# A change to a kernel

A Trainium2 kernel in raw Bass. Each change is traced through the code before it is run; then its result is given, and at the end why.

## The inputs

From the reference program:

~~~python
D_MODEL = 1024
BATCH = 1
SEQ = 256
DEPTH = 1
HEAD_DIM = 64
BLOCK_Q = 128
N_SB_HEADS = 4
DIL_PATTERNS = ((128, 1), (512, 4), (2048, 16))
N_DIL_GROUPS = len(DIL_PATTERNS)
N_DIL_HEADS = 4
N_FOX_HEADS = 4
N_DIFF_HEADS = 4
DIFF_QK_DIM = HEAD_DIM // 2
N_BRANCH = 4
BRANCH_WIDTH = 4 * HEAD_DIM
D_FF = 4 * D_MODEL
RMS_EPS = 1e-6
N_ALIBI = N_DIL_GROUPS * N_DIL_HEADS + N_DIFF_HEADS
SB_W = N_SB_HEADS * HEAD_DIM
DIL_W = N_DIL_GROUPS * N_DIL_HEADS * HEAD_DIM
FOX_W = N_FOX_HEADS * HEAD_DIM
DIFF_QK_W = N_DIFF_HEADS * 2 * DIFF_QK_DIM
DIFF_V_W = N_DIFF_HEADS * HEAD_DIM
GATE_W = N_BRANCH * D_MODEL
SPLIT_SIZES = (SB_W,) * 3 + (DIL_W,) * 3 + (FOX_W,) * 3 + (N_FOX_HEADS,) + (DIFF_QK_W, DIFF_QK_W, DIFF_V_W) + (GATE_W,)
D_IN = sum(SPLIT_SIZES)
SPLIT_OFFSETS = tuple(sum(SPLIT_SIZES[:i + 1]) for i in range(len(SPLIT_SIZES) - 1))
D_MIX = D_MODEL
ATTN_WIDTH = D_MIX // 2
CONV_WIDTH = D_MIX - ATTN_WIDTH
N_HEADS = 8
CONV_KERNEL = 31
MOBA_BLOCK = 256
def setup_inputs(seed=0):
    out = dict(first_inputs(seed))
    for name, value in second_inputs(seed + 1).items():
        if name != "x":
            out[name + "_2"] = value
    return out
def setup_inputs(seed=0):
    import zlib
    import numpy as np
    out = dict(_drawn_inputs(seed))
    spreads = {}
    factors = {'lambda_k1': 2.991,
     'lambda_q2': 5.798,
     'lambda_k2': 5.549,
     'norm1_g_2': 5.032,
     'glu_b_2': 5.659,
     'q_norm_g_2': 8.0,
     'k_norm_g_2': 8.0,
     'dw_b_2': 10.284,
     'conv_ln_g_2': 18.052,
     'conv_ln_b_2': 20.333,
     'norm2_g_2': 3.906}
    for name, (base, spread) in spreads.items():
        noise = np.random.default_rng([zlib.crc32(name.encode()), seed]).standard_normal(out[name].shape)
        drawn = base * np.exp(spread * noise) if base else spread * noise
        out[name] = __import__('jax').numpy.asarray(drawn.astype(out[name].dtype))
    for name, factor in factors.items():
        out[name] = (out[name] * factor).astype(out[name].dtype)
    return out
~~~

## The kernel

This version passes the check below. Parts that the changes do not touch are left out, as marked.

~~~python
import concourse.bass as bass
from concourse import mybir
from contextlib import ExitStack
F32 = mybir.dt.float32
F32R = mybir.dt.float32r
ALU = mybir.AluOpType
ACT = mybir.ActivationFunctionType
AX = mybir.AxisListType
D = 1024
S = 256
EPS = 1e-6
DFF1 = 4096
DFF2 = 2816
NRAW = 4
NSPL = 3
# ... lines 16 to 53 left out
QP = [(c, col, dst, sc) for c in range(10) for col, kind, dst, sc in PAIRS[c] if kind == "qk"]
VP = {4: (10, 11, 12, 13), 6: (14, 15, 16, 17), 8: (18, 19, 20, 21), 10: (22, 22, 23, 23), 16: (29, 30, 32, 33),
      18: (34, 35, 36, 37), 20: (41, 42, 43, 44), 22: (45, 46, 47, 48)}
CH2 = [(2048, 512), (1536, 512), (0, 512), (512, 512), (1024, 512)]
HC2 = [4, 4, 4, 4, 4, 2]
# ... lines 59 to 66 stand in the diff
    kind, h, q = TASKS[n]
    return (3 if kind == "dil" else 1) * (q + 1)
def timetable1():
    bg = {s: [] for s in range(72)}
    for i, (c, col, dst, sc) in enumerate(QP):
        first = i == 0 or QP[i - 1][0] != c
        s = 4 * c + (4 if first else 6 if c == 6 else 5) if c < 8 else 43 if first else 45
# ... lines 74 to 85 left out
    for n, a in enumerate(starts):
        kind, h, q = TASKS[n]
# ... lines 88 to 110 left out
def timetable2():
# ... lines 112 to 116 left out
    bg[9] += [("ut", 1), ("ug", 1), ("ph", 0)]
    bg[10] += [("ph", 1)]
    for i, (a, b, c) in enumerate(((11, 13, 14), (12, 14, 15), (15, 17, 18), (16, 18, 19))):
# ... lines 120 to 126 stand in the diff
        bg[s].sort(key=lambda x: rank.get(x[0], 2))
    return bg
class Gate:
# ... lines 130 to 132 left out
    def wait_ge(self, sem, v):
        if v > self.had.get(sem.num, 0):
            self.e.wait_ge(sem, v)
            self.had[sem.num] = v
# ... lines 137 to 139 left out
def build(nc, ctx, x_d, w_in, w_br, w_out, w_up, w_dn, w_in2, w_out2, w_g2, w_u2, w_gu, w_d2, par_d, par2_d, cst_d, tw_d, out_d):
    def sb(name, shape, dt=F32, c=ctx):
        return c.enter_context(nc.sbuf_tensor(name, shape, dt))
# ... lines 143 to 145 left out
    whi = sb("whi", [128, NSPL, 2048], F32R)
    wlo = sb("wlo", [128, NSPL, 2048], F32R)
    xr = sb("xr", [128, 2, D])
    Ahi = sb("Ahi", [128, 8, S], F32R)
    Alo = sb("Alo", [128, 8, S], F32R)
# ... lines 151 to 158 left out
    with ExitStack() as r2:
# ... lines 160 to 163 left out
        r1 = ExitStack()
# ... lines 165 to 186 left out
        g2 = ExitStack()
        par2 = sb("par2", [128, 1024 + 128 + 256], c=g2)
        ch = sb("ch", [128, 2, 288], c=g2)
        hp = sb("hp", [128, 4, 144], c=g2)
# ... lines 191 to 198 stand in the diff
    TT = ctx.enter_context(nc.psum_tensor("TT", [128, 1024], F32))
    OO = ctx.enter_context(nc.psum_tensor("OO", [128, 512], F32))
    bank = {0: b[0][:], 1: b[1][:], 2: b[2][:], 3: SS[:, 0:512], 4: SS[:, 512:1024],
            5: TT[:, 0:512], 6: TT[:, 512:1024], 7: OO[:]}
    def sem(name):
        return ctx.enter_context(nc.semaphore(name))
    d_raw = [sem(f"d_raw{i}") for i in range(NRAW)]
    d_piece = [sem(f"d_piece{i}") for i in range(4 * NPC)]
    d_x00, d_x01, d_x1, d_par, d_cst, d_cs1, d_par2, d_tw, d_tw3, d_hp, d_out = [
        sem(n) for n in ("d_x00", "d_x01", "d_x1", "d_par", "d_cst", "d_cs1", "d_par2", "d_tw", "d_tw3", "d_hp",
                         "d_out")]
    s_mm, s_xt, s_tp = sem("s_mm"), sem("s_xt"), sem("s_tp")
    s_sz, s_sc, s_spv = sem("s_sb_scores"), sem("s_sb_sums"), sem("s_sb_pv")
    s_z, s_t, s_o, s_fc = sem("s_scores"), sem("s_pturn"), sem("s_pv"), sem("s_fsum")
    s_ut, s_rt, s_cp = sem("s_uturn"), sem("s_rturn"), sem("s_convpe")
    s_az, s_at, s_ap, s_l1, s_l2 = sem("s_a_scores"), sem("s_a_turn"), sem("s_a_pv"), sem("s_ln1"), sem("s_ln2")
    s_hi, s_xh, s_ev, s_sq = sem("s_whi"), sem("s_xhi"), sem("s_evac"), sem("s_squares")
    s_lx, s_tpa, s_sl, s_sx = sem("s_lamexp"), sem("s_pair_act"), sem("s_sb_ln"), sem("s_sb_exp")
# ... lines 217 to 223 stand in the diff
        sem(n) for n in ("s_flogit", "s_pair_dve", "s_sb_mask", "s_sb_soft", "s_sb_sub", "s_sb_out")]
    s_zf, s_m, s_cb, s_w, s_fm, s_fq, s_nl = [
        sem(n) for n in ("s_bias", "s_max", "s_combine", "s_write", "s_fmin", "s_fcum", "s_nlf")]
    s_dn, s_gm, s_mix, s_res, s_rr, s_ra = [
        sem(n) for n in ("s_diffnorm", "s_gated", "s_mixed", "s_resid", "s_ropetab", "s_roped")]
    s_ug, s_rv, s_am, s_al, s_ca, s_cf, s_lv = [
        sem(n) for n in ("s_glu", "s_r4", "s_a_max", "s_a_recip", "s_convdve", "s_convfin", "s_lnnorm")]
    s_hv, s_vt, s_r1s = sem("s_hturn"), sem("s_pair_turn"), sem("s_rootscaled")
    s_dve = sem("s_dve_step")
    s_rs, s_pm, s_pg, s_pad, s_qz = [sem(n) for n in ("s_rsqrt", "s_mixadd", "s_gfin", "s_pad", "s_qzero")]
    s_pool = sem("s_pool_step")
# ... lines 235 to 237 left out
    ident = cst[:, 0:128]
    g_mix = cst[:, 128:136]
    maskF = cst[:, 136:392]
# ... lines 241 to 249 left out
    units = []
    def add_unit(src, k0, kn, c0, n):
        v = src[k0 * 128:(k0 + kn) * 128, c0:c0 + n].rearrange("(k p) n -> p k n", p=128)
        units.append((v, kn, n))
        return len(units) - 1
    groups = {}
    unit_of = {}
    def group(i, *tag):
        unit_of[tag] = i
# ... lines 259 to 265 stand in the diff
        for n in range(4):
            for t in range(2):
                group(u[n // 2], "br", hf, n, t)
    def plan_out(name, src):
# ... lines 270 to 273 left out
        for n, t in PLAIN:
            group(u[1][n], name, 1, n, t)
    def plan_down(name, src, j, kn):
        if kn == 4:
# ... lines 278 to 287 left out
        for ui, t in PLAIN:
# ... lines 289 to 297 left out
        for ui, t in PLAIN:
# ... lines 299 to 309 left out
    nu = len(units)
    free_at = {}
    for tag, i in unit_of.items():
        free_at[i] = groups[tag] + 1
    turn = groups["wo", 1, 0, 0]
    split_after = {}
    for i in range(NPC + 1, nu):
        g = free_at[i - 2] - 1
        if g >= turn:
            g = free_at[i - NSPL]
        assert g not in split_after, (g, i)
        split_after[g] = i
    HALF = [4 * (i + 1) if i < NPC else 4 * NPC + i - NPC + 1 for i in range(nu)]
    def landed(i):
        return d_raw[i % NRAW], 16 * (i // NRAW + (1 if i % NRAW >= NPC else 0))
    def done(*tag):
        return groups[tag] + 1
    X = {}
    for key in [("A", t, h) for t in range(2) for h in range(2)] + [("B", t, h) for h in range(2) for t in range(2)] \
# ... lines 329 to 332 left out
        X[key] = len(X)
    HV = {("H", j): i for i, j in enumerate(range(1, 7))}
    HV.update({("G", j): 6 + i for i, j in enumerate(range(6))})
    XT = {key: i for i, key in enumerate(k for k in X if not (k[0] == "Y" and k[2]) and k[:2] not in HV)}
    XG = {key: i for i, key in enumerate(k for k in X if k[0] in ("A", "N1", "N2", "N3"))}
    RS = {key: i for i, key in enumerate(["r1", "d0", "d1", "r2", "r3", "r4", "q0", "q1", "q2", "q3", "l0", "l1", "r5"])}
# ... lines 339 to 357 left out
    rp8, rpv, rpr = [stat(8) for _ in range(4)], [stat(8) for _ in range(4)], [stat(8) for _ in range(4)]
# ... lines 359 to 365 left out
    BG1, BG2 = timetable1(), timetable2()
# ... lines 367 to 390 left out
    def rope_buf(i):
        rt = (PT2, S2)[i % 2].rearrange("p a b -> p (a b)")
        return rt[:, 0:512], rt[:, 512:1024]
# ... lines 394 to 419 left out
    def _(e):
        w = Gate(e)
        def load(i):
            v, kn, n = units[i]
# ... lines 424 to 428 left out
        def load_piece(i, k):
            v, kn, n = units[i]
# ... lines 431 to 467 left out
    def _(e):
        w = Gate(e)
        gone = {}
        def clear(bk):
            if bk in gone:
                w.wait_ge(*gone[bk])
# ... lines 474 to 477 left out
        def turn_x(key, src, n=4):
            bk = xbank[key]
            clear(bk)
            turn4(bank[bk], src, n).then_inc(s_xt, 1)
            gone[bk] = (s_xg, XG[key] + 1) if key in XG else (s_xl, X[key] + 1)
        count = [0]
        def product(tag, hi, lo, k0, t, bank_of, first, last, kr=None, at=None, cols=None):
# ... lines 485 to 487 left out
            v, kn, n = units[i]
# ... lines 489 to 533 left out
        def sz(h):
# ... lines 535 to 539 left out
            Z = bank[bk]
# ... lines 541 to 564 left out
        def z(n):
            kind, h, qb = TASKS[n]
# ... lines 567 to 583 left out
            Z = bank[bk]
# ... lines 585 to 619 left out
        def pv(n):
            kind, h, qb = TASKS[n]
            kn = qb + 1
# ... lines 623 to 625 left out
            else:
                w.wait_ge(s_ev, 16 if kind == "fox" else 20)
# ... lines 628 to 657 left out
        def stages1(s):
            for name, i in BG1[s]:
# ... lines 660 to 671 left out
                elif name == "pv":
                    pv(i)
                elif name == "fc":
# ... lines 675 to 730 stand in the diff
            for n in range(4):
                for t in range(2):
                    g = 8 * hf + 2 * n + t
                    bk = BR[g % 6]
                    w.wait_ge(s_xl, X["B", t, n // 2] + 1)
                    clear(bk)
# ... lines 737 to 742 left out
        def turn_res(name, t, n):
            key = (name, t, n)
            base = {"N1": 0, "N2": 4, "N3": 8}[name]
            w.wait_ge(s_res, base + ORD.index((t, n)) + 1)
            turn_x(key, xr[:, t, 512 * n:512 * n + 512])
        for n in range(2):
            for t in range(2):
                bk = W_ACC[t, n]
                w.wait_ge(s_xl, X["M", t, 0] + 1)
# ... lines 752 to 757 left out
        for k, (t, n) in enumerate(ORD):
            bk = W_ACC[t, n]
            w.wait_ge(s_xl, X["M", t, 1] + 1)
# ... lines 761 to 764 left out
        def up(name, j, src, hi, lo, tail=None):
            for q, (ui, t) in enumerate(PLAIN):
                bk = 1 + t
                if src:
                    w.wait_ge(s_xl, X[src, t, ui] + 1)
# ... lines 770 to 774 left out
        def down(name, j, key, last, tail=None):
            hi, lo = hhi[:, j % 2], hlo[:, j % 2]
            for k, (n, t) in enumerate(PLAIN):
                bk = W_ACC[t, n]
                w.wait_ge(s_xl, X[key, j, t] + 1)
# ... lines 780 to 806 left out
        def rturn(i):
            w.wait_ge(s_ra, i + 1)
            clear(5 + i % 2)
            turn4(bank[5 + i % 2], rope_buf(i)[0]).then_inc(s_rt, 1)
            gone[5 + i % 2] = (s_q2, i + 1)
        def conv(m):
            i = m // 4
            if m == 0:
                w.wait_ge(s_ph, 2)
                w.wait_ge(d_hp, 64)
                w.wait_ge(d_tw, 48)
                clear(7)
            if m == 12:
                w.wait_ge(d_tw3, 16)
            for j in range(4 * (m % 4), 4 * (m % 4) + 4):
                ins = e.matmul(bank[7][:, 128 * i:128 * i + 128], tw[:, i % 3, 128 * j:128 * j + 128],
                               hp[:, i, j:j + 128], start=j == 0, stop=j == NSH - 1)
            if m % 4 == 3:
                ins.then_inc(s_cp, 1)
                gone[7] = (s_cf, 1)
# ... lines 827 to 839 stand in the diff
            w.wait_ge(s_ae, h + 1)
            clear(bk)
            turn4(bank[bk], S2[:, h % 3, :], 3).then_inc(s_at, 1)
            gone[bk] = (s_ac, h + 1)
        def ap(h):
            w.wait_ge(s_ev, 36 + 10)
            w.wait_ge(s_ac, h + 1)
            clear(0)
# ... lines 848 to 860 left out
        for i in range(5):
            for q, (ui, t) in enumerate(PLAIN):
                w.wait_ge(s_xl, X["N2", t, ui] + 1)
# ... lines 864 to 915 left out
        for n in range(2):
            for t in range(2):
                bk = W_ACC[t, n]
                w.wait_ge(s_xl, X["Y", t, 0] + 1)
# ... lines 920 to 946 left out
        for t in range(2):
            w.wait_ge(s_xl, X["G", 5, t] + 1)
# ... lines 949 to 952 left out
    def _(e):
        w = Gate(e)
        n_own = [0]
        def own(ins):
            ins.then_inc(s_act, 1)
            n_own[0] += 1
            return n_own[0]
        def split_hi(i):
            v, kn, n = units[i]
            s, r, m = i % NSPL, i % NRAW, kn * n
            w.wait_ge(*landed(i))
            if i >= NSPL:
                w.wait_ge(s_mm, free_at[i - NSPL])
            e.copy(whi[:, s, 0:m], raw[:, r, 0:m]).then_inc(s_hi, 1)
        def piece_hi(i, k):
            n = units[i][2]
            w.wait_ge(d_piece[4 * i + k], 16)
            e.copy(whi[:, i, k * n:k * n + n], raw[:, i, k * n:k * n + n]).then_inc(s_hi, 1)
        def after(*tag):
            if groups[tag] in split_after:
                split_hi(split_after[groups[tag]])
        def x_hi(key, src=None):
# ... lines 975 to 979 left out
            e.copy(ph, src).then_inc(s_xh, 1)
        e.dma_start(cst[:, 0:136], cst_d[:, 0:136]).then_inc(d_cst, 16)
        e.preload_act_table_set("natural_log_exp_and_others")
        def input_hi(t, h):
            w.wait_ge(s_xg, XG["A", t, h] + 1)
            x_hi(("A", t, h), ys[:, t, 512 * h:512 * h + 512].rearrange("p (k q) -> p k q", k=4))
# ... lines 986 to 1007 stand in the diff
        def evac(c, t):
            w.wait_ge(s_mm, done("p1", c, 1, t))
            w.wait_ge(s_rs, RS["r1"] + 1)
            r = r1_[:, t:t + 1]
            if c >= 10:
# ... lines 1013 to 1016 left out
                e.mul(o, bank[t], r).then_inc(s_ev, 1)
# ... lines 1018 to 1043 left out
        def sm(h):
# ... lines 1045 to 1047 left out
            w.wait_ge(s_act, k)
            k = own(e.activation(L, L, ACT.Exp, scale=-1.0))
            w.wait_ge(s_act, k)
# ... lines 1051 to 1055 left out
        def x(n):
            kind, h, qb = TASKS[n]
# ... lines 1058 to 1067 left out
        def pc(n):
# ... lines 1069 to 1072 left out
            e.copy(PT[:, n % 2, 0:128 * nb], T[:, 0:128 * nb]).then_inc(s_pc, 1)
        def fl():
            w.wait_ge(s_f, 2)
            k = own(e.activation(e1, ff, ACT.Abs))
            w.wait_ge(s_act, k)
            k = own(e.activation(e1, e1, ACT.Exp, scale=-1.0))
            w.wait_ge(s_act, k)
            e.activation(e1, e1, ACT.Ln, bias=1.0).then_inc(s_fl, 1)
        def stages1(s):
            for name, i in BG1[s]:
# ... lines 1083 to 1091 left out
                    pc(i)
                elif name == "fl":
                    fl()
# ... lines 1095 to 1105 stand in the diff
            o = 1024 * (m % 4) + 512 * (m // 4)
            k = 2 * (m % 4) + m // 4
            w.wait_ge(s_ev, 2 * (10 + k) + 2)
# ... lines 1109 to 1125 left out
        def norm_turn(name, t, n, o):
            base = {"N1": 0, "N3": 8}[name]
            w.wait_ge(s_res, base + ORD.index((t, n)) + 1)
# ... lines 1129 to 1153 left out
        def relu2(j, t):
            o = ust[:, j % 2, t, :]
            w.wait_ge(s_mm, done("up", j, 1, t))
            w.wait_ge(s_rs, RS["r2"] + 1)
# ... lines 1158 to 1160 left out
            w.wait_ge(s_act, k)
            e.activation(o, o, ACT.Square).then_inc(s_up, 1)
        def hidden_hi(j):
            for t in range(2):
                if j >= 2:
                    w.wait_ge(s_mm, done("dn", j - 2, 1, 1))
# ... lines 1167 to 1193 left out
        def turn2(t, n):
            w.wait_ge(s_res, 4 + ORD.index((t, n)) + 1)
# ... lines 1196 to 1201 left out
        def evac2(i, t):
            w.wait_ge(s_mm, done("p2", i, 1, t))
# ... lines 1204 to 1211 left out
            e.mul(o, bank[P2B[i % 2][t]], r).then_inc(s_ev, 1)
        def gs(t):
            w.wait_ge(s_ut, t + 1)
            for k in range(4):
# ... lines 1216 to 1221 stand in the diff
            u0 = 15 + 64 * t
            for k in range(2):
                u = tg[:, t, 128 * k:128 * k + 128].rearrange("p (u r) -> p r u", r=2)
                for i, p in ((2 * k, 0), (2 * k + 1, 64)):
                    e.copy(hp[p:p + 64, i, u0:u0 + 64], u[p:p + 64, 0, :])
                ins = e.copy(odd[:, k, u0:u0 + 64], u[:, 1, :])
            ins.then_inc(s_ph, 1)
        def r0(i):
            w.wait_ge(s_ev, 36 + 4 + i + 1)
            w.wait_ge(s_var, RS[f"q{i - 2}"] + 1 if i > 1 else 0)
            e.activation(tg[:, i % 2, :], ust[:, i // 2, i % 2, :], ACT.Square).then_inc(s_rq, 1)
        def r2(i):
# ... lines 1234 to 1236 left out
            ts = slice(128 * t, 128 * t + 128)
            if qk:
                e.copy(qk2T[:, 8:12, ts], src).then_inc(s_q2, 1)
                return
# ... lines 1241 to 1246 stand in the diff
            w.wait_ge(s_am, h + 1)
# ... lines 1248 to 1253 stand in the diff
            e.copy(PT2[:, h % 2, 0:384], bank[tbank["a", h]][:, 0:384]).then_inc(s_ac, 1)
        def aw(h):
            w.wait_ge(s_ap, h + 1)
            w.wait_ge(s_al, h + 1)
            w.wait_ge(s_ut, 4)
            e.mul(ys[:, 0, 64 * h:64 * h + 64], bank[0][:, 0:64], stat_s[h][:, 0:1])
            e.mul(ys[:, 1, 64 * h:64 * h + 64], bank[0][:, 64:128], stat_s[h][:, 1:2]).then_inc(s_aw, 1)
        def stages2(s):
            for name, i in BG2[s]:
# ... lines 1263 to 1266 left out
                elif name == "r0":
                    r0(i)
                elif name == "r2":
                    r2(i)
        for i in range(5):
            for q, (ui, t) in enumerate(PLAIN):
                if q == 0 and i:
# ... lines 1274 to 1280 stand in the diff
                        fin_square(t_, n_)
# ... lines 1282 to 1295 stand in the diff
            if 1 <= k < 9:
                ac(k - 1)
            if k > 1:
# ... lines 1299 to 1314 left out
        def silu(j, t):
            n = 128 * HC2[j]
            w.wait_ge(s_mm, done("g", j, 1, t))
            w.wait_ge(s_rs, RS["r5"] + 1)
            w.wait_ge(s_u2, 2 * (j - 1) + t + 1)
            e.activation(ys[:, t, 0:n], bank[1 + t][:, 0:n], ACT.Silu, scale=r5_[:, t:t + 1]).then_inc(s_sg, 1)
        def gated_hi(j):
            for t in range(2):
                if j >= 2:
                    w.wait_ge(s_mm, done("d2", j - 2, 1, 1))
# ... lines 1325 to 1353 left out
    def _(e):
        w = Gate(e)
        n_own = [0]
        def own(ins):
            ins.then_inc(s_dve, 1)
            n_own[0] += 1
            return n_own[0]
        def split_lo(i):
            v, kn, n = units[i]
            s, r, m = i % NSPL, i % NRAW, kn * n
            w.wait_ge(s_hi, HALF[i])
            e.tensor_tensor(wlo[:, s, 0:m], raw[:, r, 0:m], whi[:, s, 0:m].bitcast(F32), ALU.subtract).then_inc(s_lo, 1)
        def piece_lo(i, k):
            n = units[i][2]
            a = slice(k * n, k * n + n)
            w.wait_ge(s_hi, HALF[i] - 3 + k)
            e.tensor_tensor(wlo[:, i, a], raw[:, i, a], whi[:, i, a].bitcast(F32), ALU.subtract).then_inc(s_lo, 1)
        split_done = [NPC]
        def before(*tag):
            i = split_after.get(groups[tag] - 1)
            if i is not None and i > split_done[0]:
                split_lo(i)
                split_done[0] = i
        def x_lo(key, src=None):
# ... lines 1378 to 1381 left out
            w.wait_ge(s_xh, X[key] + 1)
            e.tensor_tensor(pl, src, ph.bitcast(F32), ALU.subtract).then_inc(s_xl, 1)
        def x_gain(key, col, dst):
# ... lines 1385 to 1387 left out
            e.tensor_tensor(dst, ps, col.unsqueeze(2).broadcast_to([128, 4, 128]), ALU.mult).then_inc(s_xg, 1)
        def variance(key, v, src, count):
            e.tensor_scalar(v, src, 1.0 / count, EPS, ALU.mult, ALU.add).then_inc(s_var, 1)
        def input_gain(t, h):
            x_gain(("A", t, h), g_mix[:, 4 * h:4 * h + 4],
                   ys[:, t, 512 * h:512 * h + 512].rearrange("p (k q) -> p k q", k=4))
        def input_lo(t, h):
            x_lo(("A", t, h), ys[:, t, 512 * h:512 * h + 512].rearrange("p (k q) -> p k q", k=4))
# ... lines 1396 to 1415 stand in the diff
        lo_, _ = PAR["lam"]
        k = own(e.tensor_tensor(lscr, par[:, lo_:lo_ + 64], par[:, lo_ + 64:lo_ + 128], ALU.mult))
        w.wait_ge(s_dve, k)
        e.tensor_reduce(lamt, lscr.rearrange("p (a b) -> p a b", a=2), AX.X, ALU.add).then_inc(s_lam, 1)
        split_lo(2)
        w.wait_ge(s_rs, RS["r1"] + 1)
        e.tensor_scalar(r1q, r1_, 0.125, None, ALU.mult)
        e.tensor_scalar(r1d, r1_, 32 ** -0.5, None, ALU.mult).then_inc(s_r1s, 1)
        e.tensor_tensor(gg, pcol("g_fin", 0, 8), pcol("g_n1", 0, 8), ALU.mult)
        w.wait_ge(s_lx, 1)
        k = own(e.tensor_tensor(lam, lame[:, 0:1], lame[:, 1:2], ALU.subtract))
        w.wait_ge(s_dve, k)
        k_nlam = own(e.tensor_scalar(nlam, lam, -1.0, -0.2, ALU.mult, ALU.add))
        def flogit(t):
            w.wait_ge(s_ev, 2 * 7 + t + 1)
            w.wait_ge(s_rs, RS["r1"] + 1)
            e.scalar_tensor_tensor(out=ff[:, 4 * t:4 * t + 4], in0=bank[t][:, 256:260], scalar=r1_[:, t:t + 1],
                                   in1=pcol("b_f", 0, 4), op0=ALU.mult, op1=ALU.add).then_inc(s_f, 1)
# ... lines 1434 to 1468 left out
        def sm(h):
# ... lines 1470 to 1472 left out
            e.tensor_tensor(Sb[:, h % 2, 0:384], bank[zbank["sb", h]][:, 0:384], c1("MB"), ALU.add).then_inc(s_sm, 1)
        def ss(h):
            zm, L = Sb[:, h % 2, 0:384], Sb[:, h % 2, 384:768]
            w.wait_ge(s_sl, h + 1)
            e.scalar_tensor_tensor(out=L, in0=zm, scalar=0.0, in1=L, op0=ALU.max, op1=ALU.add).then_inc(s_ss, 1)
# ... lines 1478 to 1480 left out
            e.tensor_tensor(zm, zm, bank[tbank["sb", h]][:, 0:384], ALU.subtract).then_inc(s_su, 1)
# ... lines 1482 to 1484 left out
                ins = e.tensor_copy(ys[:, qb, 64 * h:64 * h + 64], bank[obank["sb", h]][:, 64 * qb:64 * qb + 64])
            ins.then_inc(s_so, 1)
        def z(n):
            kind, h, qb = TASKS[n]
# ... lines 1489 to 1520 left out
        def cb(n):
            kind, h, qb = TASKS[n]
# ... lines 1523 to 1529 left out
            e.scalar_tensor_tensor(out=P[:, 0:m], in0=P[:, m:2 * m], scalar=co, in1=P[:, 0:m], op0=ALU.mult,
                                   op1=ALU.add).then_inc(s_cb, 1)
# ... lines 1532 to 1535 left out
        def wr(n):
            kind, h, qb = TASKS[n]
            o = {"dil": 256, "fox": 512, "diff": 768}[kind] + 64 * h
            w.wait_ge(s_o, n + 1)
            w.wait_ge(s_dve, k_rl[n])
            e.tensor_scalar(ys[:, qb, o:o + 64], bank[obank[n]][:, 0:64], stat_l[n % 8], None, ALU.mult).then_inc(s_w, 1)
# ... lines 1542 to 1556 left out
        def dn(t):
# ... lines 1558 to 1560 left out
            w.wait_ge(s_dve, k)
            k = own(e.tensor_reduce(rs4[t], nsq[:].rearrange("p (h d) -> p h d", h=4), AX.X, ALU.add))
            w.wait_ge(s_dve, k)
            variance(f"d{t}", rv4[t], rs4[t], 64)
        def de(t):
            y3 = ys[:, t, 768:1024].rearrange("p (h d) -> p h d", h=4)
            w.wait_ge(s_rs, RS[f"d{t}"] + 1)
            k = own(e.tensor_tensor(y3, y3, rr4[t].unsqueeze(2).broadcast_to([128, 4, 64]), ALU.mult))
            w.wait_ge(s_dve, k)
            e.scalar_tensor_tensor(out=y3, in0=y3, scalar=0.8,
                                   in1=pcol("g_diff", 0, 64).unsqueeze(1).broadcast_to([128, 4, 64]),
                                   op0=ALU.mult, op1=ALU.mult).then_inc(s_dn, 1)
        def stages1(s):
            for name, i in BG1[s]:
# ... lines 1575 to 1601 left out
                    dn(i)
                elif name == "de":
                    de(i)
# ... lines 1605 to 1611 stand in the diff
                if c == 7 and q == 3:
                    flogit(0)
                stages1(4 * c + q)
        def gated(hf, n, t):
# ... lines 1616 to 1619 left out
            w.wait_ge(s_mm, done("br", hf, n, t))
            w.wait_ge(s_sig, 4 * hf + n + 1)
            if n == 0:
                w.wait_ge(s_xt, XT["B", t, hf] + 1)
                e.tensor_tensor(mx, sg, bk, ALU.mult).then_inc(s_gm, 1)
                return
            if n < 3:
                e.tensor_tensor(sg, sg, bk, ALU.mult).then_inc(s_gm, 1)
                return
            e.tensor_tensor(bk, sg, bk, ALU.mult).then_inc(s_gm, 1)
            w.wait_ge(s_gm, g + 1)
            w.wait_ge(s_pm, 4 * hf + 2 + t + 1)
            e.tensor_tensor(mx, mx, bk, ALU.add).then_inc(s_mix, 1)
# ... lines 1633 to 1642 left out
        def residual(base, t, n):
            xs = xr[:, t, 512 * n:512 * n + 512]
            e.tensor_tensor(xs, xs, bank[W_ACC[t, n]], ALU.add).then_inc(s_res, 1)
        def gained(key, col, between=None):
            dst = tg[:, XG[key] % 2, :].rearrange("p (k q) -> p k q", k=4)
            if XG[key] >= 6:
                w.wait_ge(s_xl, X[[q for q in XG if XG[q] == XG[key] - 2][0]] + 1)
# ... lines 1650 to 1653 left out
        def out_proj(name, norm, base, gain):
# ... lines 1655 to 1668 left out
            for k, (t, n) in enumerate(ORD):
                w.wait_ge(s_mm, done(name, 1, n, t))
# ... lines 1671 to 1677 left out
        def stats(key, o, sq):
# ... lines 1679 to 1682 left out
            w.wait_ge(s_dve, k)
# ... lines 1684 to 1706 left out
        def hidden_lo(j):
            for t in range(2):
                if j >= 2:
                    w.wait_ge(s_mm, done("dn", j - 2, 1, 1))
# ... lines 1711 to 1733 left out
        for k, (t, n) in enumerate(ORD):
            w.wait_ge(s_mm, done("dn", 7, n, t))
# ... lines 1736 to 1740 left out
        def stats2():
# ... lines 1742 to 1746 left out
            w.wait_ge(s_rs, RS["r3"] + 1)
            e.tensor_tensor(sm_, o4v[:, :, 0], o4v[:, :, 1], ALU.add)
            k = own(e.tensor_tensor(r3s, r3_, r3_, ALU.mult))
            w.wait_ge(s_dve, k)
            k = own(e.tensor_tensor(sm_, sm_, r3s, ALU.mult))
            w.wait_ge(s_dve, k)
            variance("r4", v, sm_, D)
            for t in range(2):
                ins = e.tensor_scalar(xr[:, t, :], xr[:, t, :], r3_[:, t:t + 1], None, ALU.mult)
            k_x = own(ins)
            w.wait_ge(s_rs, RS["r4"] + 1)
            e.tensor_tensor(r4_, r3_, r, ALU.mult).then_inc(s_rv, 1)
            return k_x
        def r0(i):
            w.wait_ge(s_rq, i + 1)
# ... lines 1762 to 1768 stand in the diff
            o3_ = ust[:, qk, t, :].rearrange("p (h d) -> p h d", h=8)
            w13, w23 = w1.rearrange("p (h d) -> p h d", h=8), w2.rearrange("p (h d) -> p h d", h=8)
            of = (qk * 2 + t) * 64
            cA = RT[:, of:of + 64].unsqueeze(1).broadcast_to([128, 8, 64])
            sA = RT2[:, of:of + 32].unsqueeze(1).broadcast_to([128, 8, 32])
            sB = RT2[:, of + 32:of + 64].unsqueeze(1).broadcast_to([128, 8, 32])
            w.wait_ge(s_ev, 36 + 4 + i + 1)
            w.wait_ge(s_rt, i - 1)
            w.wait_ge(s_rr, 1)
            e.tensor_tensor(w13, o3_, cA, ALU.mult)
# ... lines 1779 to 1790 stand in the diff
            w.wait_ge(s_pad, 1)
            src = bank[tbank["u", 0, t]]
            for k in range(2):
                e.scalar_tensor_tensor(
                    out=ch[:, k, 30 + 128 * t:158 + 128 * t], in0=src[:, 128 * k:128 * k + 128],
                    scalar=pcol("glu_b", k), in1=ca[:, k, 128 * t:128 * t + 128], op0=ALU.add, op1=ALU.mult)
            for k in range(2, 4):
                ins = e.scalar_tensor_tensor(
                    out=tg[:, t, 128 * k - 256:128 * k - 128], in0=src[:, 128 * k:128 * k + 128],
                    scalar=pcol("glu_b", k), in1=ca[:, k, 128 * t:128 * t + 128], op0=ALU.add, op1=ALU.mult)
# ... lines 1801 to 1803 left out
        def conv(n):
            for i in range(n_tap[0], min(n_tap[0] + n, 62)):
                j, k = i // 2, i % 2
                x = ch[:, k, j:j + 256]
                tap = pcol("dw_w", 31 * k + j)
                w.wait_ge(s_dve, k_tap[k])
                if j == 0:
                    w.wait_ge(s_ug, 2)
                    k_tap[k] = own(e.tensor_scalar(ca[:, k, :], x, tap, pcol("dw_b", k), ALU.mult, ALU.add))
                elif j < 30:
                    k_tap[k] = own(e.scalar_tensor_tensor(out=ca[:, k, :], in0=x, scalar=tap, in1=ca[:, k, :],
                                                          op0=ALU.mult, op1=ALU.add))
                else:
                    ev = lambda a: a.rearrange("p (u r) -> p r u", r=2)
                    e.scalar_tensor_tensor(out=cdv[:, k, :].rearrange("p (r u) -> p r u", r=2), in0=ev(x), scalar=tap,
                                           in1=ev(ca[:, k, :]), op0=ALU.mult, op1=ALU.add).then_inc(s_ca, 1)
            n_tap[0] += n
        def am(h):
            Z = bank[zbank["a", h]]
            nm = stat_m[h]
            w.wait_ge(s_az, h + 1)
            e.tensor_reduce(nm[:, 0:1], Z[:, 0:128], AX.X, ALU.max, negate=True)
            e.tensor_reduce(nm[:, 1:2], Z[:, 128:384], AX.X, ALU.max, negate=True).then_inc(s_am, 1)
        def at(h):
            w.wait_ge(s_ae, h + 1)
            e.reciprocal(stat_s[h], stat_s[h]).then_inc(s_al, 1)
        def stages2(s):
            for name, i in BG2[s]:
                if name == "ra":
                    ra(i)
                elif name == "cv":
                    conv(i)
# ... lines 1836 to 1861 stand in the diff
        e.tensor_tensor(cph, bank[7].rearrange("p (i u) -> p i u", i=NT),
                        pcol("dwb_ph", 0, NT).unsqueeze(2).broadcast_to([128, NT, 128]), ALU.add).then_inc(s_cf, 1)
        def ln():
            for p in range(2):
                w.wait_ge(s_l1, p + 1)
                k = own(e.bn_stats(bs[p], bank[NBK[p]]))
                w.wait_ge(s_dve, k)
                k = own(e.bn_aggr(mv[p], bs[p]))
                w.wait_ge(s_dve, k)
                variance(f"l{p}", lnv[p], mv[p][:, 1:2], 1)
            for p in range(2):
                w.wait_ge(s_rs, RS[f"l{p}"] + 1)
                e.tensor_scalar(ys[:, p, 512:1024], bank[NBK[p]], mv[p][:, 0:1], lnr[p], ALU.subtract,
                                ALU.mult).then_inc(s_lv, 1)
        w.wait_ge(s_dve, k_x)
        out_proj("wo2", "N3", 8, "g_n2")
        def gate_up(j, t):
            n = 128 * HC2[j]
            src = bank[1 + t][:, 0:512] if j < 5 else bank[1 + t][:, 256:512]
            w.wait_ge(s_mm, done("u" if j < 5 else "g", j, 1, t))
            w.wait_ge(s_sg, 2 * j + t + 1)
            w.wait_ge(s_rs, RS["r5"] + 1)
            if j >= 2:
                w.wait_ge(*turned(("G", j - 2, t)))
            e.scalar_tensor_tensor(out=ust[:, j % 2, t, 0:n], in0=src, scalar=r5_[:, t:t + 1],
                                   in1=ys[:, t, 0:n], op0=ALU.mult, op1=ALU.mult).then_inc(s_u2, 1)
        def gated_lo(j):
            for t in range(2):
                if j >= 2:
                    w.wait_ge(s_mm, done("d2", j - 2, 1, 1))
# ... lines 1892 to 1926 left out
        for t in range(2):
            for n in range(2):
                w.wait_ge(s_mm, done("d2", 5, n, t))
# ... lines 1930 to 1975 left out
def _constants():
    import numpy as np
    q = np.arange(128)
    ident = np.eye(128, dtype=np.float32)
    tri = np.where(q[None, :] <= q[:, None], 0.0, NEG).astype(np.float32)
    maskF = np.concatenate([np.zeros((128, 128), np.float32), tri], axis=1)
# ... lines 1982 to 2022 left out
def kernel(**inputs):
# ... lines 2024 to 2038 left out
    ident, tables = _constants()
# ... lines 2040 to 2048 left out
    args, ins = [], {}
# ... lines 2050 to 2057 left out
~~~

## The check

Each version is built for the chip and then run in the instruction-level simulator with its race detector on. The run must end, and the outputs must be finite and agree with the reference within bounds. A version can fail by a data race, a semaphore race, a deadlock, NaN or inf, wrong values, a read of memory that it has not written, or a refusal by the build. The simulator fills memory that was never written with NaN and refuses most reads of bytes that still belong to an earlier tile. The race detector takes semaphore waits and drains, with what follows from them, as order. Queue order serves between TensorE's matmuls and transposes, except in the row-tile case below; on another engine it does not order a compute instruction's write after an earlier compute instruction's read, whatever the distance. It also counts as data races, when nothing orders them, two engines on one PSUM bank and 32-partition quadrant, reads included; two matmuls from different row tiles of one tiling mode into one bank and quadrant; and two Pool instructions in which different Q7 cores both read or both write the same 16 partitions, the cores being counted from each operand's start partition. A wait on an engine's compute instruction covers its earlier compute instructions. Most reads of SBUF or PSUM bytes last written under another tensor's name are refused, padding included.

## Change 1, to the kernel above

~~~diff
--- before.py
+++ after.py
@@ -59,8 +59,11 @@
 W_ACC = {(0, 0): 3, (1, 0): 4, (0, 1): 7, (1, 1): 0}
 BR = [7, 0, 1, 2, 3, 4]
 P2B = [(1, 2), (0, 7)]
+FIRST = [(0, 0), (1, 0), (0, 1), (1, 1)]
 PLAIN = [(0, 0), (0, 1), (1, 0), (1, 1)]
 ORD = [(0, 0), (1, 0), (0, 1), (1, 1)]
+def order1(c):
+    return FIRST if c == 0 else PLAIN
 TASKS = [("dil", h, q) for h in range(4) for q in range(2)] + [("fox", h, q) for h in range(4) for q in range(2)] \
     + [("diff", h, q) for h in range(4) for q in range(2)]
 def blocks_of(n):
@@ -120,7 +123,7 @@
         bg[a] += [("r0", i), ("ra", i)]
         bg[b].append(("r1", i))
         bg[c].append(("r2", i))
-    for s, n in ((10, 7), (14, 3), (16, 2), (18, 2)):
+    for s, n in ((10, 7), (13, 2), (14, 4), (16, 3), (17, 2), (18, 3)):
         bg[s].append(("cv", n))
     rank = {"r1": 0, "ug": 0, "r0": 1, "ra": 1}
     for s in bg:
@@ -191,8 +194,7 @@
         ca = sb("ca", [128, 4, S], c=g2)
         PT2 = sb("PT2", [128, 2, 512], c=g2)
         S2 = sb("S2", [128, 3, 384], c=g2)
-        identR = sb("identR", [128, 128], F32R, c=g2)
-        triR = sb("triR", [128, 128], F32R, c=g2)
+        amask = sb("amask", [128, 384], c=g2)
         g2.close()
     b = [ctx.enter_context(nc.psum_tensor(f"b{i}", [128, 512], F32)) for i in range(3)]
     SS = ctx.enter_context(nc.psum_tensor("SS", [128, 1024], F32))
@@ -217,7 +219,7 @@
     s_e, s_pc, s_fl, s_sig, s_up = sem("s_exp"), sem("s_pcopy"), sem("s_fln"), sem("s_sigmoid"), sem("s_relu2")
     s_gs, s_rq, s_q2, s_ae, s_ac = sem("s_glusig"), sem("s_rsq"), sem("s_qk2"), sem("s_a_exp"), sem("s_a_copy")
     s_tri, s_aw, s_ln, s_sg, s_u2 = sem("s_masks"), sem("s_a_write"), sem("s_lnsilu"), sem("s_silu"), sem("s_gateup")
-    s_ph = sem("s_phases")
+    s_ph, s_rw = sem("s_phases"), sem("s_ropewritten")
     s_act = sem("s_act_step")
     s_lo, s_xg, s_xl, s_var, s_lam = sem("s_wlo"), sem("s_xgain"), sem("s_xlo"), sem("s_var"), sem("s_lam")
     s_f, s_tpd, s_sm, s_ss, s_su, s_so = [
@@ -259,7 +261,7 @@
         groups[tag] = len(groups)
     for c, (c0, n) in enumerate(CH1):
         u = [add_unit(w_in, 0, 4, c0, n), add_unit(w_in, 4, 4, c0, n)]
-        for ui, t in PLAIN:
+        for ui, t in order1(c):
             group(u[ui], "p1", c, ui, t)
     for hf in range(2):
         u = [add_unit(w_br, 4 * p, 4, 512 * hf, 512) for p in range(2)]
@@ -675,56 +677,19 @@
                     fc()
                 elif name == "tt":
                     tt(i)
-        def first(kind, ui, t, kc):
-            v, kn, n = units[ui]
-            a = slice(kc * n, kc * n + n)
-            ts = slice(128 * t, 128 * t + 128)
-            if kind == "hh":
-                w.wait_ge(s_xh, X["A", t, ui] + 1)
-                w.wait_ge(s_hi, HALF[ui] - 3 + kc)
-                lhs, rhs = Ahi[:, 4 * ui + kc, ts], whi[:, ui, a]
-            elif kind == "hl":
-                w.wait_ge(s_lo, HALF[ui] - 3 + kc)
-                lhs, rhs = Ahi[:, 4 * ui + kc, ts], wlo[:, ui, a]
-            else:
-                w.wait_ge(s_xl, X["A", t, ui] + 1)
-                lhs, rhs = Alo[:, 4 * ui + kc, ts], whi[:, ui, a]
-            return e.matmul(bank[t][:, 0:n], lhs, rhs, start=(kind, ui, kc) == ("hh", 0, 0),
-                            stop=(kind, ui, kc) == ("hl", 1, 3))
-        def firsts(kind, ui, t, *kcs):
-            for kc in kcs:
-                ins = first(kind, ui, t, kc)
-            return ins
-        firsts("hh", 0, 0, 0, 1)
-        firsts("hl", 0, 0, 0)
-        firsts("hh", 0, 0, 2, 3)
-        firsts("lh", 0, 0, 0)
-        w.wait_ge(d_x1, 16)
-        for h in range(2):
-            turn_x(("A", 1, h), xr[:, 1, 512 * h:512 * h + 512])
-        firsts("lh", 0, 0, 1, 2, 3)
-        firsts("hl", 0, 0, 1, 2)
-        firsts("hh", 1, 0, 0, 1)
-        firsts("lh", 1, 0, 0, 1)
-        firsts("hh", 0, 1, 0, 1, 2, 3)
-        firsts("hl", 0, 0, 3).then_inc(s_mm, 1)
-        firsts("hl", 0, 1, 0, 1, 2, 3)
-        firsts("hh", 1, 0, 2, 3)
-        firsts("lh", 1, 0, 2, 3)
-        firsts("lh", 0, 1, 0, 1, 2, 3).then_inc(s_mm, 1)
-        firsts("hl", 1, 0, 0, 1)
-        firsts("hh", 1, 1, 0, 1, 2, 3)
-        firsts("hl", 1, 0, 2, 3).then_inc(s_mm, 1)
-        firsts("lh", 1, 1, 0, 1, 2, 3)
-        firsts("hl", 1, 1, 0, 1, 2, 3).then_inc(s_mm, 1)
-        count[0] = 4
-        for c in range(1, 18):
-            for q, (ui, t) in enumerate(PLAIN):
-                if ui == 0:
+        for c in range(18):
+            for q, (ui, t) in enumerate(order1(c)):
+                if ui == 0 and c:
                     w.wait_ge(s_ev, 2 * (c - 1) + t + 1)
                     if c == 8:
                         w.wait_ge(s_f, t + 1)
+                if c == 0:
+                    w.wait_ge(s_xl, X["A", t, ui] + 1)
                 product(("p1", c, ui, t), Ahi, Alo, 4 * ui, t, lambda c0, t=t: bank[t], ui == 0, ui == 1)
+                if c == 0 and q == 0:
+                    w.wait_ge(d_x1, 16)
+                    for h in range(2):
+                        turn_x(("A", 1, h), xr[:, 1, 512 * h:512 * h + 512])
                 stages1(4 * c + q)
         gone[0], gone[1] = (s_ev, 35), (s_ev, 36)
         for hf in range(2):
@@ -827,13 +792,10 @@
         def az(h):
             bk = zbank["a", h] = 3 + h % 2
             w.wait_ge(s_q2, 4)
-            clear(bk)
+            w.wait_ge(s_tri, h + 1)
             Z, q, k = bank[bk], qk2T[:, 4 * (h % 2) + h // 2, :], qk2T[:, 8 + h // 2, :]
-            w.wait_ge(s_tri, 1)
-            e.matmul(Z[:, 0:128], q[:, 0:128], k[:, 0:128], start=True, stop=False)
-            e.matmul(Z[:, 0:128], identR[:], triR[:], start=False, stop=True)
-            e.matmul(Z[:, 128:384], q[:, 128:256], k, start=True, stop=False)
-            e.matmul(Z[:, 256:384], identR[:], triR[:], start=False, stop=True).then_inc(s_az, 1)
+            e.matmul(Z[:, 0:128], q[:, 0:128], k[:, 0:128], start=False, stop=True, skip_group_check=True)
+            e.matmul(Z[:, 128:384], q[:, 128:256], k, start=False, stop=True, skip_group_check=True).then_inc(s_az, 1)
             gone[bk] = (s_ae, h + 1)
         def at(h):
             bk = tbank["a", h] = next_t()
@@ -986,22 +948,22 @@
         def input_square(t):
             e.activation(gates[:, t, 0:1024], xr[:, t, :], ACT.Square, accum_out=ss1[:, t:t + 1]).then_inc(s_sq, 1)
         piece_hi(0, 0)
+        input_hi(0, 0)
         piece_hi(0, 1)
-        input_hi(0, 0)
         piece_hi(0, 2)
+        input_hi(0, 1)
         piece_hi(0, 3)
-        input_hi(0, 1)
         piece_hi(1, 0)
         piece_hi(1, 1)
-        input_hi(1, 0)
-        piece_hi(1, 2)
-        piece_hi(1, 3)
-        input_hi(1, 1)
         w.wait_ge(d_x00, 16)
         w.wait_ge(d_x01, 16)
         input_square(0)
+        piece_hi(1, 2)
+        input_hi(1, 0)
+        piece_hi(1, 3)
         w.wait_ge(d_x1, 16)
         input_square(1)
+        input_hi(1, 1)
         split_hi(2)
         w.wait_ge(s_lam, 1)
         e.activation(lame, lamt, ACT.Exp).then_inc(s_lx, 1)
@@ -1095,11 +1057,11 @@
                 elif name == "tu":
                     x_hi(("B", i % 2, i // 2))
         for c in range(18):
-            for q, (ui, t) in enumerate(PLAIN):
+            for q, (ui, t) in enumerate(order1(c)):
                 after("p1", c, ui, t)
                 if q == 0 and c:
                     evac(c - 1, 1)
-                if q == 3:
+                if q == (2 if c == 0 else 3):
                     evac(c, 0)
                 stages1(4 * c + q)
         def sigmoid(m):
@@ -1216,6 +1178,13 @@
                 ins = e.activation(ca[:, k, 128 * t:128 * t + 128], bank[tbank["u", 1, t]][:, 128 * k:128 * k + 128],
                                    ACT.Sigmoid, bias=pcol("glu_b", 4 + k))
             ins.then_inc(s_gs, 1)
+        def r1(i):
+            w1 = rope_buf(i)[0]
+            w.wait_ge(s_rw, i + 1)
+            w.wait_ge(s_rs, RS[f"q{i}"] + 1)
+            for h in range(8):
+                ins = e.mul(w1[:, 64 * h:64 * h + 64], w1[:, 64 * h:64 * h + 64], rpr[i][:, h:h + 1])
+            ins.then_inc(s_ra, 1)
         def ph(t):
             w.wait_ge(s_ug, t + 1)
             w.wait_ge(s_pad, 1)
@@ -1241,6 +1210,8 @@
             w.wait_ge(s_qz, 3)
             e.mul(qk2T[0:64, 0:4, ts], src[0:64], 0.125)
             e.mul(qk2T[64:128, 4:8, ts], src[64:128], 0.125).then_inc(s_q2, 1)
+        def put_mask(h):
+            e.copy(bank[3 + h % 2][:, 0:384], amask[:]).then_inc(s_tri, 1)
         def am(h):
             Z, P = bank[zbank["a", h]], S2[:, h % 3, :]
             nm, l = stat_m[h], stat_s[h]
@@ -1248,6 +1219,9 @@
             w.wait_ge(s_at, h - 2)
             e.activation(P[:, 0:128], Z[:, 0:128], ACT.Exp, bias=nm[:, 0:1], accum_out=l[:, 0:1])
             e.activation(P[:, 128:384], Z[:, 128:384], ACT.Exp, bias=nm[:, 1:2], accum_out=l[:, 1:2]).then_inc(s_ae, 1)
+            if h < 6:
+                w.wait_ge(s_ae, h + 1)
+                put_mask(h + 2)
         def ac(h):
             w.wait_ge(s_at, h + 1)
             w.wait_ge(s_ap, h - 1)
@@ -1274,7 +1248,11 @@
                     evac2(i - 1, 1)
                 if q == 3:
                     evac2(i, 0)
-                after("p2", i, ui, t)
+                for name, h in BG2[4 * i + q]:
+                    if name == "r1":
+                        r1(h)
+                if 4 * i + q != 18:
+                    after("p2", i, ui, t)
                 if i == 0 and q == 0:
                     turn2(1, 1)
                     for t_, n_ in ORD:
@@ -1282,14 +1260,20 @@
                 stages2(4 * i + q)
                 if 4 * i + q == 1:
                     w.wait_ge(d_cs1, 32)
-                    e.copy(identR[:], ident)
-                    e.copy(triR[:], maskF[:, 128:256]).then_inc(s_tri, 1)
+                    e.copy(amask[:, 0:128], maskF[:, 128:256])
+                    k = own(e.copy(amask[:, 128:384], maskF))
+                    w.wait_ge(s_act, k)
+                    w.wait_ge(s_res, 8)
+                    for h in range(2):
+                        put_mask(h)
                 if 4 * i + q == 7:
                     e.preload_act_table_set("natural_log_exp_and_others")
         evac2(4, 1)
         for k in range(10):
             if k < 8:
                 am(k)
+            if k == 0:
+                after("p2", 4, *PLAIN[2])
             if k == 4:
                 w.wait_ge(s_cp, 1)
                 e.dma_start(tw[:, 0, :], tw_d[:, 3 * 2048:4 * 2048]).then_inc(d_tw3, 16)
@@ -1396,20 +1380,20 @@
         w.wait_ge(d_cst, 16)
         input_gain(0, 0)
         piece_lo(0, 0)
-        input_gain(0, 1)
         input_lo(0, 0)
         piece_lo(0, 1)
+        input_gain(0, 1)
         piece_lo(0, 2)
         input_lo(0, 1)
-        input_gain(1, 0)
         piece_lo(0, 3)
-        input_gain(1, 1)
-        input_lo(1, 0)
         piece_lo(1, 0)
         piece_lo(1, 1)
+        input_gain(1, 0)
+        piece_lo(1, 2)
+        input_lo(1, 0)
+        piece_lo(1, 3)
+        input_gain(1, 1)
         input_lo(1, 1)
-        piece_lo(1, 2)
-        piece_lo(1, 3)
         w.wait_ge(s_sq, 2)
         variance("r1", r1v, ss1, D)
         w.wait_ge(d_par, 16)
@@ -1605,7 +1589,7 @@
                 elif name == "tu":
                     x_lo(("B", i % 2, i // 2))
         for c in range(18):
-            for q, (ui, t) in enumerate(PLAIN):
+            for q, (ui, t) in enumerate(order1(c)):
                 before("p1", c, ui, t) if c or q else None
                 if c == 8 and q == 0:
                     flogit(1)
@@ -1762,7 +1746,6 @@
             k = own(e.tensor_reduce(rp8[i], tg[:, i % 2, :].rearrange("p (h d) -> p h d", h=8), AX.X, ALU.add))
             w.wait_ge(s_dve, k)
             variance(f"q{i}", rpv[i], rp8[i], 64)
-        k_ra = {}
         def ra(i):
             qk, t = i // 2, i % 2
             w1, w2 = rope_buf(i)
@@ -1779,12 +1762,7 @@
             e.tensor_tensor(w23[:, :, 0:32], o3_[:, :, 32:64], sA, ALU.mult)
             k = own(e.tensor_tensor(w23[:, :, 32:64], o3_[:, :, 0:32], sB, ALU.mult))
             w.wait_ge(s_dve, k)
-            k_ra[i] = own(e.tensor_tensor(w1, w1, w2, ALU.add))
-        def r1(i):
-            w13 = rope_buf(i)[0].rearrange("p (h d) -> p h d", h=8)
-            w.wait_ge(s_dve, k_ra[i])
-            w.wait_ge(s_rs, RS[f"q{i}"] + 1)
-            e.tensor_tensor(w13, w13, rpr[i].unsqueeze(2).broadcast_to([128, 8, 64]), ALU.mult).then_inc(s_ra, 1)
+            e.tensor_tensor(w1, w1, w2, ALU.add).then_inc(s_rw, 1)
         def ug(t):
             w.wait_ge(s_ut, 2 + t + 1)
             w.wait_ge(s_gs, t + 1)
@@ -1836,26 +1814,26 @@
         for i in range(5):
             for q, (ui, t) in enumerate(PLAIN):
                 for name, h in BG2[4 * i + q]:
-                    if name == "r1":
-                        r1(h)
-                    elif name == "r0":
+                    if name == "r0":
                         r0(h)
                 if i == 0 and q == 0:
                     before("p2", 0, ui, t)
                     turn2(1, 1)
                     k_x = stats2()
-                before("p2", i, ui, t)
+                if 4 * i + q != 19:
+                    before("p2", i, ui, t)
                 stages2(4 * i + q)
                 for name, h in BG2[4 * i + q]:
                     if name == "ug":
                         ug(h)
-        before("wo2", 0, 0, 0)
         for k in range(10):
             if k < 8:
                 am(k)
             if 1 <= k < 9:
                 at(k - 1)
-            conv(6 if k < 8 else 1)
+            conv(6 if k == 0 else 4 if k < 8 else 5 if k == 8 else 4)
+            if k == 8:
+                split_lo(split_after[groups["p2", 4, 1, 0]])
         x_lo(("Y", 0, 0))
         x_lo(("Y", 1, 0))
         w.wait_ge(s_cp, NT)
~~~

### Trace

1. Hunks in order.
- `FIRST` and `order1(c)`: the phase 1 order for c=0 becomes (0,0),(1,0),(0,1),(1,1).
- `timetable2`: conv tap counts change and add steps 13 and 17.
- `identR`/`triR` (1024 B per partition) become `amask` (1536 B).
- A new semaphore `s_rw`.
- Grouping through `order1`.
- TensorE: the hand-ordered `firsts` are replaced by `product` for c=0, banks 0 and 1.
- `az`: the mask matmuls and `clear` are removed; both products use `start=False` in banks 3/4.
- ScalarE: the input pieces are reordered, `evac(0,0)` moves to q=2, and `r1` and `put_mask` are new. The split after step 18 is deferred behind `am(0)`.
- VectorE: the input pieces are reordered, `r1` is gone, `ra` signals `s_rw`, step 19's `before` and the wo2 `before` are removed. `split_lo` moves to k=8, and the final tap counts change.

2. Does the new group order break the split bookkeeping? c=0 gives groups 0..3 as (0,0),(1,0),(0,1),(1,1), so `free_at` is 3 for unit 0 and 4 for unit 1. With NPC=2 (units 0 and 1 are loaded in pieces), unit 3 gets g = `free_at[1]-1` = 3 and unit 4 gets g = 5. The keys differ. `split_hi(3)` waits `s_mm` 3, which is exactly the last use of unit 0, and it sits after tag (1,1), group 3. VectorE meets it at c=1, q=0. `done("p1",0,1,0)` = 2, matching TensorE's second product, so `evac(0,0)` at q=2 reads a finished bank 0. c=1 and c=17 keep `PLAIN`. This closes.

3. Can the reordered start deadlock? ScalarE's `s_hi` order is 00,01,02,03,10,11,12,13, and VectorE's `s_lo` order is the same. `s_xg`, `s_xh` and `s_xl` all run (0,0),(0,1),(1,0),(1,1), matching X and XG. Product (0,0) needs unit 0 and `s_xl` 1. VectorE reaches `piece_lo(0,3)` before it asks for `input_gain(1,0)`, and ScalarE reaches piece (1,1) without any half of t=1. TensorE then turns both halves of x row 1. `input_gain(1,0)` runs, ScalarE's `input_hi(1,0)` gets `s_xg` 3, and VectorE's `piece_lo(1,2)` was already served. `piece_lo(1,3)` needs ScalarE past `input_hi(1,0)`, which holds. `input_gain(1,1)` precedes `input_lo(1,1)`, and `input_hi(1,1)` follows. The chain ends.

4. Are operand waits lost with `firsts`? The new line `w.wait_ge(s_xl, X["A", t, ui] + 1)` covers Alo. It also covers Ahi, because `x_lo` itself waited on `s_xh`. The weight waits are inside `product`, whose body is left out; it already serves units 2 and up by unit index, and `HALF` gives 4 and 8 for units 0 and 1. `count` now begins at 0, which is where group 0 lies.

5. Is amask formed correctly? `maskF` is [zeros, tri]. Columns 0:128 of amask take `maskF[:,128:256]` = tri, and columns 128:384 take zeros and tri. The old matmuls added tri at 0:128 and 256:384, the same content. The copies wait `d_cs1` 32, and `w.wait_ge(s_act, k)` on the second covers the first before `put_mask` reads. The old occupants of the 512 extra bytes are in left-out lines; growth is small and the total cannot be formed.

6. Does `start=False` add to the mask? The Trainium skill's PSUM page says that ScalarE writes leave the written bits alone, and that a matmul without `first_mm` adds where the bit is set and overwrites where it is clear. It warns that only a zero seed is safe in general. So the bits of banks 3 and 4 have to be traced. `W_ACC` assigns banks 3 and 4 to (0,0) and (1,0), 512-column outputs over all 128 partitions. Their last printed matmul writers before attention are the dn groups, read by the residual that raises `s_res` to 8. These leave all 512 columns set. Phase 2 uses `P2B` = (1,2),(0,7); rope turns use 5 and 6; conv uses 7; `ap` uses 0. `az(0)` itself no longer issues a start, so bits stay set for h=2..7. A turn of an N2 block in bank 3 or 4 would leave only some columns set; `xbank` is left out, and every printed turn destination in this phase is 5 or 6.

7. Are banks 3/4 guarded without `clear`? `put_mask(0)` and `put_mask(1)` come after `w.wait_ge(s_res, 8)`, so VectorE's reads of dn, and the matmuls before them, are ordered. They raise `s_tri` to 1 and 2; `az(h)` waits h+1. `am(h)` on ScalarE waits `s_am` h+1 (VectorE's maxima of that bank done, and through it `s_az`), then waits its own `s_ae` h+1 before `put_mask(h+2)`. For h=0 this writes bank 3 and gives `s_tri` 3 for `az(2)`. For h=5 it writes bank 4, `s_tri` 8, for `az(7)`. h=6 and h=7 write no mask. No collision and no missing count. The mask output is fp32, legal for ScalarE into PSUM.

8. Could the wait of `am` form a cycle with `az`? `az(h+2)` needs `put_mask(h+2)`, which needs only `am(h)`; TensorE reached `az(h)` earlier. Closed.

9. Rope on ScalarE: `ra(i)` signals `s_rw` on its last add; `r1(i)` waits i+1 and `s_rs` for q_i, then eight disjoint in-place multiplies with a [128,1] scale from `rpr[i]`. The last raises `s_ra`, which covers the earlier ones. `rturn(i)` waits `s_ra`. Is w2's read in `ra(0)` ordered before its rewrite in `ra(2)`, now that the `s_dve` wait is gone? `ra(2)` waits `s_rt` 1, reached through `s_rw`, `s_ra` and `rturn(0)`, so yes.

10. Stage positions: `ra` at 11,12,15,16 needs `s_ev` 41,42,43,44. ScalarE gives these at steps 11 (q=3), 12 (q=0), 15 and 16. `r1` at 13,14,17,18 comes two steps later and needs VectorE work already served by ScalarE and, behind it, GpSimd's `s_rs` for q_i. `s_rq` for `r0` is raised in ScalarE's step of the same number. No cycle.

11. Later PT2/S2 reuse: `am(0)` on ScalarE writes S2 after `s_am`, which follows `s_az`, which TensorE issues after all four rope turns (`s_q2` 4). Closed.

12. Deferred split: p2 split keys fall at `free_at` of unit i-3, that is steps 0, 2, 4, 6 and so on. Step 18 has one and step 19 has none, so removing `before("wo2",0,0,0)` drops nothing. Step 19's `before` looked up step 18's split, which becomes the explicit `split_lo` at k=8. The next key is group 20, beyond both. ScalarE issues the high half after `am(0)`, still ahead of later splits, so counts keep their order. The low half precedes `x_lo(("Y",...))`, which wo2 needs first. `split_done` is not raised, but no later lookup hits that key. The raw slot frees later, delaying only the load four units on; the loader's placing of the `hp` transfers is left out, but they depend on steps 9 and 10.

13. Taps: 7+2+4+3+2+3 = 21. The loop adds 6+4*7 = 34 for 55, then 5 gives 60, and the last call takes 2 of its 4, reaching 62. All 31 by 2 taps are done, each behind its `k_tap` wait; `s_ca` still fires twice.

14. Weighing: no certain fault was met. The riskiest new access is the accumulation onto the ScalarE-written mask in banks 3/4. It closes on `w.wait_ge(s_res, 8)` and the `s_tri` counts for order, and on the full-width dn matmuls for the set bits. What stays open is the unseen `xbank` of the N2 turns. The forecast is that the version passes.

Verdict before the run: it passes the check (chance of passing: 83 in 100).

### Result

The version passed the check.

## Why change 1 passed

A near version deadlocked:

~~~text
DeadlockException: Deadlock detected!
simulate(): machine quiescent with 70 timeline(s) still parked — deadlock:
  core 0 I-3272: parked on SemWait { wait: SyncWait { sync_type: semaphore, id: 157, ant_name: Some("s_a_exp"), wait_mode: sem_ge_imm, wait_value: Some(1), wait_reg: None }, receive_overhead_ns: 29 }
  core 0 I-343: parked on SemWait { wait: SyncWait { sync_type: semaphore, id: 141, ant_name: Some("s_whi"), wait_mode: sem_ge_imm, wait_value: Some(94), wait_reg: None }, receive_overhead_ns: 0 }
[cut]
~~~

From that version to this one (the hunks that bear on the fault; 8 others are left out):

~~~diff
--- before.py
+++ after.py
@@ -1856,5 +1821,6 @@
                     turn2(1, 1)
                     k_x = stats2()
-                before("p2", i, ui, t)
+                if 4 * i + q != 19:
+                    before("p2", i, ui, t)
                 stages2(4 * i + q)
                 for name, h in BG2[4 * i + q]:
~~~

The easiest place to break is the deferred split. ScalarE skips `after` at step 18 and runs `after("p2", 4, *PLAIN[2])` only once `am(0)` is issued. That `am(0)` waits for VectorE's maxima through `w.wait_ge(s_am, h + 1)`. VectorE's `before` looks one group back, so at step 19 it would find step 18's split and call `split_lo`, which waits on `s_hi`. `if 4 * i + q != 19:` prevents this; `split_lo(split_after[groups["p2", 4, 1, 0]])` supplies the low half at k == 8, after VectorE's `am(0)`.

The near version calls `before` at step 19 without the test. VectorE then waits for the high half, ScalarE for `s_am`, and VectorE's `am(0)` stands behind its own wait: a cycle. The message fits. The `s_whi` wait at 94 (I-343) is likely the sync engine's loader, at the load four units on; the `s_a_exp` wait at 1 (I-3272) is likely TensorE's `at(0)`, starved because `am(0)` never ran. VectorE's wait in `split_lo` and ScalarE's own wait would be in the cut part.

The rule comes from the code: each engine's queue waits in order, so a wait must not precede the work that its signal needs. The near version's eight other hunks are not printed, so their part cannot be checked here; the printed one is enough to make this cycle.

On a chip. No chip run of this version is shown, and a pass in the simulator leaves that open.

The trace in hindsight. The forecast was right. Step 12 decided it: it saw that step 19's lookup becomes the explicit `split_lo` at k=8, and that ScalarE issues the high half after `am(0)`. It did not draw the cycle that an unskipped step 19 lookup makes, and step 8 closed `am` without naming VectorE's place in that chain.

Recounted: split keys at the even steps from 0 to 18 and then at 20, `s_ev` 41 to 44, `s_tri` 3 and 8, 62 taps. Step 2 inferred NPC=2. Steps 4 and 6 leaned on the unseen body of `product` and the unseen `xbank`, step 5 on unseen space; the build settles the space, and the pass settles the other doubts for the simulator only. Step 12 left the loader's lines open.

To carry over. When one engine's deferred signal moves behind a step that needs a second engine, find every place where the second engine waits for that signal, lookups one group later included, and check that none precedes the work the first engine needs.
